# A change to a kernel

A Trainium2 kernel in raw Bass. Each change is traced through the code before it is run; then its result is given, and at the end why.

## The inputs

From the reference program:

~~~python
D_MODEL = 1024
BATCH = 1
SEQ = 1024
DEPTH = 1
DEC_BATCH = 8
DEC_SEQ = 8
PAST_LEN = 4096
PAGE_SIZE = 128
MLA_HEADS = 8
NOPE_DIM = 64
ROPE_DIM = 32
V_DIM = 64
Q_LORA = 384
KV_LORA = 256
MLA_WIDTH = MLA_HEADS * V_DIM
MLA_SCALE = (NOPE_DIM + ROPE_DIM) ** -0.5
ROPE_THETA = 10000.0
Q_BLOCK = 128
CONV_DIM = D_MODEL // 2
CONV_WIDTH = 3
MEM_LEN = 256
X_HEADS = 4
X_HEAD_DIM = 128
X_WIDTH = X_HEADS * X_HEAD_DIM
X_SCALE = X_HEAD_DIM ** -0.5
N_BRANCH = 3
NORM_EPS = 1e-6
DEEPNORM_ALPHA = (2 * DEPTH) ** 0.25
DEEPNORM_BETA = (8 * DEPTH) ** -0.25
NEG_INF = -1e30
SPLIT_SIZES = (Q_LORA, KV_LORA, ROPE_DIM, MLA_WIDTH,
               CONV_DIM, CONV_DIM, CONV_DIM, CONV_DIM,
               X_WIDTH, X_WIDTH, N_BRANCH * D_MODEL)
IN_COLS = int(sum(SPLIT_SIZES))
SPLIT_POINTS = tuple(int(v) for v in np.cumsum(SPLIT_SIZES)[:-1])
kernel_name = "hybrid_mla_shortconv_memxattn_step"
~~~

The reference program's inputs, by name, type and shape:

~~~text
x_prompt: float32 [1, 1024, 1024]
x_sample: float32 [8, 8, 1024]
mem_prompt: float32 [1, 256, 1024]
cache_ckv: float32 [1, 320, 128, 256]
cache_kr: float32 [1, 320, 128, 32]
cache_conv: float32 [1, 8, 2, 512]
cache_mem_k: float32 [1, 8, 256, 4, 128]
cache_mem_v: float32 [1, 8, 256, 4, 128]
page_table: int32 [8, 32]
w_in: float32 [1, 1024, 7328]
q_norm_g: float32 [1, 384]
kv_norm_g: float32 [1, 256]
w_uq: float32 [1, 384, 768]
w_uk: float32 [1, 256, 8, 64]
w_uv: float32 [1, 256, 8, 64]
conv_w: float32 [1, 3, 512]
w_mk: float32 [1, 1024, 512]
w_mv: float32 [1, 1024, 512]
w_p_mla: float32 [1, 512, 1024]
w_p_conv: float32 [1, 512, 1024]
w_p_x: float32 [1, 512, 1024]
w_o: float32 [1, 1024, 1024]
ln_g: float32 [1, 1024]
ln_b: float32 [1, 1024]
~~~

## The kernel

This version passes the check below. Parts that the changes do not touch are left out, as marked.

~~~python
from contextlib import ExitStack
import numpy as np
import concourse.bass as bass
from concourse import mybir
F32 = mybir.dt.float32
F32R = mybir.dt.float32r
I32 = mybir.dt.int32
ALU = mybir.AluOpType
ACT = mybir.ActivationFunctionType
AX = mybir.AxisListType.X
P = 128
BANK = 512
# ... lines 13 to 15 left out
SEQ, DECB, DECS, MEM = 1024, 8, 8, 256
CONV_W = 3
NS = DECB * DECS
T = SEQ + NS
NPT = SEQ // P
NT = NPT + 1
PAST, PAGE = 4096, 128
NPAGES = PAST // PAGE
H, NOPE, ROPE, VD = 8, 64, 32, 64
QK = NOPE + ROPE
HALF = ROPE // 2
QL, KVL = 384, 256
QT, CT = QL // P, KVL // P
MLAW, CONVD, XH, XD = H * VD, D // 2, 4, 128
XW = XH * XD
LAT = QL + KVL + ROPE
# ... lines 32 to 47 left out
PW = T // 4
# ... lines 49 to 53 left out
def f32(ap):
    return ap.bitcast(F32)
class Map:
    def __init__(self, nc, at):
        self.nc, self.at = nc, at
    def __call__(self, name, shape, dt=F32):
        n = 4
        for s in shape[1:]:
            n *= s
        t = self.nc.alloc_sbuf_tensor_at(name, shape, dt, offset=self.at)
        self.at += (n + 31) // 32 * 32
        return t
def project_latents(nc, ps, a, k, at):
# ... lines 67 to 91 left out
    uqh, uql, kvh, kvl = k["uqh"], k["uql"], k["kvh"], k["kvl"]
# ... lines 93 to 99 left out
    tok, kr = k["tok"], k["kr"]
# ... lines 101 to 111 left out
    with ExitStack() as c:
        sem = lambda n: k["sem"]("p1_" + n)
# ... lines 114 to 121 left out
        turned, xh_done, xl_done = sem("turned"), sem("xh_done"), sem("xl_done")
        wh_done, wl_done = sem("wh_done"), sem("wl_done")
        lat_done, squared, kept = sem("lat_done"), sem("squared"), sem("kept")
# ... lines 125 to 129 left out
        def _(sp):
# ... lines 131 to 139 left out
            def t_store(n):
                z, _ = t_set(n)
                kt, pp, cols = t_place(n)
                cols = slice(pp * PW + cols.start, pp * PW + cols.stop)
# ... lines 144 to 146 left out
            def b_store(n):
                blk, part, pp = n // 4, n // 2 % 2, n % 2
                kh, th = ((0, 0), (1, 0), (1, 1))[blk]
                tiles = -((2 * pp + th + 1) * -PW // P)
                sp.wait_ge((xh_done, xl_done)[part], tiles)
# ... lines 152 to 154 left out
            def x_dma(i):
                if i >= 2:
                    sp.wait_ge(turned, i - 1)
# ... lines 158 to 178 left out
            sp.wait_ge(turned, NT)
            sp.dma_start(gq[:, :], a["q_norm_g"][0].rearrange("(t p) -> p t", p=P),
                         allow_slow_non_contiguous=True).then_inc(got, 16)
            sp.dma_start(gkv[:, :], a["kv_norm_g"].broadcast_to([P, KVL])).then_inc(got, 16)
# ... lines 183 to 198 left out
        def _(pe):
            pe.wait_ge(consts, 16)
            def turn(i):
# ... lines 202 to 209 left out
                last.then_inc(turned, 1)
            def latents(i):
# ... lines 212 to 215 left out
                if i >= 2:
                    pe.wait_ge(kept, i - 1)
# ... lines 218 to 248 left out
        def _(act):
            def x_hi(i):
                r = rows(i)
                act.wait_ge(turned, i + 1)
                src = ps[:, 2 * (i % 2):2 * (i % 2) + 2, :].rearrange("p b (j w) -> p (b j) w", w=P)
                nc.scalar.activation(xh[:, :, i * P:i * P + r], src[:, :, 0:r], ACT.Copy).then_inc(xh_done, 1)
            def w_hi(u):
                hi, _, t = halves(u)
                act.wait_ge(w_got[u % RAW], 16 * (u // RAW + 1))
                nc.scalar.activation(hi[:, t, :], wr[:, u % RAW, 0:width(u)], ACT.Copy).then_inc(wh_done, 1)
            def squares(i):
                r = rows(i)
                act.wait_ge(kept, i + 1)
# ... lines 262 to 286 left out
            for j in range(2):
                nc.scalar.activation(kvh[:, j], k["ukv"][:, j], ACT.Copy).then_inc(kv_split, 1)
# ... lines 289 to 301 left out
        def _(dve):
# ... lines 303 to 307 left out
            def x_lo(i):
# ... lines 309 to 312 left out
                dve.tensor_tensor(xl[:, :, tok], src[:, :, 0:r], f32(xh[:, :, tok]), ALU.subtract).then_inc(xl_done, 1)
            def make(n):
                z, again = t_set(n)
                kt, pp, cols = t_place(n)
# ... lines 317 to 327 left out
                dve.tensor_tensor(f[:, 0:2, :], f[:, 1:4:2, :], f[:, 0:2, :], ALU.subtract).then_inc(t_step, 1)
                dve.wait_ge(t_step, 4 * n + 2)
                dve.tensor_tensor(f[:, 3, :], f[:, 3, :], f[:, 0, :], ALU.subtract).then_inc(t_step, 1)
                dve.wait_ge(t_step, 4 * n + 3)
                dve.tensor_tensor(f[:, 2, :], f[:, 2, :], f[:, 3, :], ALU.subtract).then_inc(t_step, 1)
# ... lines 333 to 338 left out
            for i in range(NT):
# ... lines 340 to 342 left out
                dve.tensor_copy(k["tok"][0:r, i, QL:LAT], ps[0:r, b + 1, 0:LAT - QL]).then_inc(kept, 1)
# ... lines 344 to 377 left out
            raw = tok[:, :, QL + KVL:LAT]
            for tt, r in ((slice(0, NPT), P), (slice(NPT, NT), NS)):
                dve.tensor_tensor(krt[0:r, tt], raw[0:r, tt], k["cos"][0:r, tt], ALU.mult)
                dve.tensor_tensor(krs[0:r, tt, 0:HALF], raw[0:r, tt, HALF:ROPE], k["sin"][0:r, tt, 0:HALF], ALU.mult)
                dve.tensor_tensor(krs[0:r, tt, HALF:ROPE], raw[0:r, tt, 0:HALF], k["sin"][0:r, tt, HALF:ROPE],
                                  ALU.mult).then_inc(kr_step, 1)
            dve.wait_ge(kr_step, 2)
            dve.tensor_tensor(kr[:, 0:NPT], krt[:, 0:NPT], krs[:, 0:NPT], ALU.add)
            dve.tensor_tensor(kr[0:NS, NPT], krt[0:NS, NPT], krs[0:NS, NPT], ALU.add)
# ... lines 387 to 390 left out
            dve.tensor_copy(k["cn"][:, :], tok[0:NS, NPT, QL:QL + KVL])
            make(NGR // 2 + 7)
        @block.gpsimd
        def _(pool):
            for u in range(NW):
                hi, lo, t = halves(u)
                pool.wait_ge(wh_done, u + 1)
                mine = slice(0, CUT if u < KT else XW)
                nc.gpsimd.tensor_tensor(lo[:, t, mine], wr[:, u % RAW, mine], f32(hi[:, t, mine]), ALU.subtract
                                        ).then_inc(wl_done, 1)
            pool.wait_ge(lat_done, NT)
            for j in range(2):
                pool.wait_ge(kv_split, j + 1)
                nc.gpsimd.tensor_tensor(kvl[:, j], k["ukv"][:, j], f32(kvh[:, j]), ALU.subtract).then_inc(kv_low, 1)
HEAD_PARTS = (2, 0, 3, 1)
# ... lines 406 to 415 stand in the diff
    k["split"] = qh, ql, kh, kl
    k["split_at"] = k["qkv_at"] + 2 * 4 * 2 * (QT + CT) * P
    assert m.at <= k["top"] - 4 * 3 * P
    order = [NPT] + list(range(NPT))
    LAST = NPT
    with ExitStack() as c:
        sem = lambda n: k["sem"]("p2_" + n)
        out = k["stored"][0]
# ... lines 424 to 437 stand in the diff
                         tok[:, 0:NPT, QL:QL + KVL]).then_inc(out, 16)
            sp.dma_start(a["new_ckv_s"][0].rearrange("b s c -> (b s) c"),
                         tok[0:NS, NPT, QL:QL + KVL]).then_inc(out, 16)
            sp.dma_start(a["new_kr_p"][0, 0].rearrange("(t p) c -> p t c", p=P), kr[:, 0:NPT, :]).then_inc(out, 16)
            sp.dma_start(a["new_kr_s"][0].rearrange("b s c -> (b s) c"), kr[0:NS, NPT, :]).then_inc(out, 16)
            sp.wait_ge(out, 64)
        @block.tensor
        def _(pe):
            def turn(p):
                i = order[p]
# ... lines 448 to 451 left out
                for t in range(QT + CT):
                    at_ = (2 * s, t * P) if t < QT else (2 * s + 1, (t - QT) * P)
                    last = pe.transpose(ps[:, at_[0], at_[1]:at_[1] + r], tok[0:r, i, t * P:(t + 1) * P],
                                        k["ident"][0:r, 0:r])
                if i == NPT:
                    last = pe.transpose(ps[0:ROPE, 2 * s + 1, CT * P:CT * P + r], kr[0:r, i, :], k["ident"][0:r, 0:r])
                last.then_inc(turned, 1)
            def queries(p):
                r, s = rows(order[p]), p % 2
# ... lines 461 to 463 left out
                    pe.wait_ge(q_kept, p)
                for half in range(2):
                    cols = slice(half * 4 * QK, (half + 1) * 4 * QK)
                    for t in range(QT):
                        for n, (x, w) in enumerate(((ch, uqh), (ch, uql), (cl, uqh))):
# ... lines 469 to 510 stand in the diff
                i = order[p]
                r, s = rows(i), p % 2
# ... lines 513 to 525 stand in the diff
            def keep_q(p):
                i = order[p]
                r = rows(i)
                act.wait_ge(q_done, p + 1)
                for half in range(2):
                    cols = slice(half * 4 * QK, (half + 1) * 4 * QK)
# ... lines 532 to 541 stand in the diff
                                     ACT.Copy).then_inc(v_kept, 1)
# ... lines 543 to 565 stand in the diff
                r, s = rows(order[p]), p % 2
# ... lines 567 to 579 stand in the diff
                r = rows(i)
                dve.wait_ge(q_kept, p + 1)
                if p:
                    dve.wait_ge(q_rope, 2 * p)
                qr = (k["q"][:, i, :] if i < NPT else k["q_s"][:, :]).rearrange("p (h n) -> p h n", n=QK)[:, :, NOPE:QK]
                cos = k["cos"][0:r, i, :].unsqueeze(1).broadcast_to([r, H, ROPE])
                sin = k["sin"][0:r, i, :].unsqueeze(1).broadcast_to([r, H, ROPE])
                dve.tensor_tensor(t1[0:r], qr, cos, ALU.mult)
                dve.tensor_tensor(t2[0:r, :, 0:HALF], qr[:, :, HALF:ROPE], sin[:, :, 0:HALF], ALU.mult)
# ... lines 589 to 611 stand in the diff
def prompt_attention(nc, ps, a, k, at):
    m = Map(nc, k["y_at"])
    k["w_mk"] = m("p4_w_mk", [P, KT, XW])
    k["mem"] = Map(nc, k["top"])("p4_mem", [P, MEM // P, D])
    m = Map(nc, at)
    qh, ql, kh, kl = k["split"]
    PR, PT, LAG = 8, 4, 3
    QB = 2 * P
    pr = m("p3_pr", [P, PR, SEQ])
    pt = m("p3_pt", [P, PT, BANK])
    low = m("p3_low", [VD, 2, QB])
    caus_r, id_r = k["caus_r"], k["id_r"]
    nmax, tot, rec = m("p3_nmax", [P, PR]), m("p3_tot", [P, PR]), m("p3_rec", [P, PR])
    assert m.at <= k["split_at"]
    blocks = [(h, j) for h in range(H) for j in BLOCKS]
    NB = len(blocks)
# ... lines 628 to 630 left out
    def turns(g):
        h = g // 4 + 1
        return [("turn", h, part) for part in ((1,), (2, 3), (0,), ())[g % 4]] if g < NB and h < H else []
    PAIRS = [[((0, 0), (0, 1)), ((0, 2), (0, 3))], [((1, 0), (2, 0))], [((2, 1), (2, 2))], [((3, 0), (3, 1))]]
    def pairs(g):
        if not 0 <= g < NB:
            return []
# ... lines 638 to 649 stand in the diff
        h, j = blocks[g]
        both = [(2 * m, 0), (2 * m, 1), (2 * m + 1, 0), (2 * m + 1, 1)]
        return both if m < j else [both[0], both[1], both[3]]
    with ExitStack() as c:
        sem = lambda n: k["sem"]("p3_" + n)
        turned, hi_done, lo_done = sem("turned"), sem("hi_done"), sem("lo_done")
# ... lines 656 to 658 left out
        mem_in, w_mk_in = sem("mem_in"), sem("w_mk_in")
        block = c.enter_context(nc.Block())
        def wait_out(eng, item):
            if item[0] == "turn":
                eng.wait_ge(lo_done, turn_no[item] + 1)
            else:
# ... lines 665 to 673 stand in the diff
        @block.sync
        def _(sp):
            sp.dma_start(k["mem"][:, :, :], a["mem_prompt"][0].rearrange("(t p) d -> p t d", p=P)).then_inc(mem_in, 16)
            sp.dma_start(k["w_mk"][:, :, :], a["w_mk"][0].rearrange("(t p) n -> p t n", p=P)).then_inc(w_mk_in, 16)
            sp.wait_ge(mem_in, 16)
            sp.wait_ge(w_mk_in, 16)
        @block.tensor
        def _(pe):
            def turn(item):
                _, n, part = item
                p = place[item]
                if p >= 2:
# ... lines 686 to 692 stand in the diff
                _, g, m = item
                p = place[item]
                wait_out(pe, ring[p - 2])
                if m == 0:
                    pe.wait_ge(normed, 2 * g + 2)
                for x, (kt, e) in enumerate(members(item)):
                    last = pe.transpose(ps[:, 4 + p % 2, x * P:(x + 1) * P],
                                        pr[:, (2 * g + e) % PR, kt * P:(kt + 1) * P], k["ident"][:, :])
                last.then_inc(turned, 1)
            def scores(n):
                h, i = units[n]
                s, b = h % 2, 2 * (n % 2)
                if h and n % NPT == 0:
                    pe.wait_ge(lo_done, 4 * h - 1)
                elif h and n % NPT == 2:
# ... lines 708 to 710 left out
                q = slice(i * P, (i + 1) * P)
                for ck in range(i // 4 + 1):
                    k0, kn = ck * BANK, min(BANK, (i + 1) * P - ck * BANK)
                    diag = ck == i // 4
                    for j, (x, w) in enumerate(((qh, kh), (qh, kl), (ql, kh))):
# ... lines 716 to 720 left out
            def values(item):
                _, g, m = item
                h, j = blocks[g]
                c = chunk_no[item]
                wait_out(pe, item)
                if m == 0 and g >= 2:
                    pe.wait_ge(y_done, g - 1)
                on = dict(start=(m == 0), stop=(m == j))
                pe.matmul(ps[0:VD, 6 + g % 2, 0:QB], k["v"][:, 2 * m, h, :], pt[:, c % PT, 0:QB], **on)
                q0 = 0 if m < j else P
                last = pe.matmul(ps[VD:2 * VD, 6 + g % 2, q0:QB], k["v"][:, 2 * m + 1, h, :],
                                 pt[:, c % PT, QB:2 * QB - q0], **on)
                last.then_inc(valued, 1)
            behind = []
            for g in range(NB + LAG):
                if g < NB:
# ... lines 737 to 743 stand in the diff
                        turn_probs(item)
# ... lines 745 to 751 stand in the diff
                    behind = pair
            for item in behind:
                values(item)
# ... lines 755 to 761 stand in the diff
                nc.scalar.activation(hi, src, ACT.Copy).then_inc(hi_done, 1)
            def keep(item):
                c = chunk_no[item]
                act.wait_ge(turned, place[item] + 1)
                if c >= PT:
                    act.wait_ge(valued, c - PT + 1)
                src, dst = chunk_ends(item)
                nc.scalar.activation(dst, src, ACT.Copy).then_inc(pt_act, 1)
            def exp(n):
                w, b = (units[n][1] + 1) * P, 2 * (n % 2)
                act.wait_ge(maxed, n + 1)
                if n >= PR:
                    act.wait_ge(turned, block_end[(n - PR) // 2])
# ... lines 775 to 778 left out
            def keep_low(g):
# ... lines 780 to 783 left out
                nc.scalar.activation(low[:, g % 2, q0:QB], ps[VD:2 * VD, 6 + g % 2, q0:QB], ACT.Copy).then_inc(low_done, 1)
            for g in range(NB + LAG + 1):
# ... lines 786 to 799 left out
        def _(dve):
            def lower(item):
                dve.wait_ge(hi_done, turn_no[item] + 1)
                src, hi, lo = turn_ends(item)
                dve.tensor_tensor(lo, src, f32(hi), ALU.subtract).then_inc(lo_done, 1)
            def keep(item):
                c = chunk_no[item]
                dve.wait_ge(turned, place[item] + 1)
# ... lines 808 to 857 left out
G = NPAGES // 4
NG = DECB * G
S, LAG, AHEAD, NAT, NSC, RAWR, IN_FLIGHT = 4, G, 6, G + 11, G + 4, 8, 4
# ... lines 861 to 919 left out
def cross_prompt(nc, ps, a, k, at, e, clear_old):
# ... lines 921 to 926 left out
    kT = m("p4_kT", [P, XH, MEM])
    PR = 4
# ... lines 929 to 940 left out
    with ExitStack() as c:
        sem = lambda n: k["sem"]("p4_" + n)
# ... lines 943 to 946 left out
        turned, kv_done, kv_kept = sem("turned"), sem("kv_done"), sem("kv_kept")
# ... lines 948 to 955 left out
        def _(sp):
            sp.dma_start(e["pages"][:, :], a["page_table"].rearrange("(o b) n -> o (b n)", o=1)
                         .broadcast_to((P, DECB * NPAGES))).then_inc(pages_in, 16)
# ... lines 959 to 970 left out
            sp.wait_ge(q_stored, 16 * 4 * CT)
# ... lines 972 to 979 left out
        def _(pe):
            for t in range(KT):
# ... lines 982 to 984 left out
                if t % 2:
                    last.then_inc(turned, 1)
            def memory(kind, low, chunks):
                for t in chunks:
                    if t % 2 == 0:
                        pe.wait_ge(ml_done, 4 if kind else t // 2 + 1)
                    pe.wait_ge(low, t + 1)
# ... lines 992 to 1033 left out
            def turn_probs(n):
                pair = n // 2
                pe.wait_ge(normed, n + 1)
                if n % 2 == 0 and pair >= 2:
                    pe.wait_ge(pt_done, pair - 1)
# ... lines 1039 to 1042 left out
            def values(f):
                _, h = units[4 * f]
                if f == 0:
                    pe.wait_ge(kv_kept, 4)
                pe.wait_ge(pt_done, 2 * f + 2)
                if f >= 2:
                    pe.wait_ge(y_kept, f - 1)
                for j in range(MT):
                    last = pe.matmul(ps[:, 5 + f % 2, :], mkv[:, 1, j, h * P:(h + 1) * P], pt[:, f % 2, j, :],
                                     start=(j == 0), stop=(j == MT - 1))
                last.then_inc(o_done, 1)
# ... lines 1054 to 1061 left out
        def _(act):
            def mem_high(z):
                act.wait_ge(turned, z + 1)
                nc.scalar.activation(memTh[:, 2 * z:2 * z + 2, :], ps[:, z, :].rearrange("p (t w) -> p t w", w=MEM),
                                     ACT.Copy).then_inc(mh_done, 1)
            def w_high(kind, t):
                nc.scalar.activation(wh[:, kind, t, :], w[kind][:, t, :], ACT.Copy).then_inc(wh_done, 1)
# ... lines 1069 to 1077 left out
            for j in range(MT):
                act.wait_ge(kv_done, MT + j + 1)
                nc.scalar.activation(mkv[:, 1, j, :], ps[:, KV_BANK[1][j], :], ACT.Copy).then_inc(kv_kept, 1)
# ... lines 1081 to 1087 left out
            def keep_probs(pair):
                f = pair // 2
                act.wait_ge(p_turned, 2 * pair + 2)
                if f >= 2:
                    act.wait_ge(o_done, f - 1)
                nc.scalar.activation(pt[:, f % 2, :, pair % 2 * 2 * P:(pair % 2 + 1) * 2 * P],
                                     ps[:, 3 + pair % 2, :].rearrange("p (j w) -> p j w", w=2 * P),
                                     ACT.Copy).then_inc(pt_done, 1)
            def keep_y(f):
                i, h = units[4 * f]
                act.wait_ge(o_done, f + 1)
                nc.scalar.activation(k["y_x"][:, h, i * P:i * P + BANK], ps[:, 5 + f % 2, :], ACT.Copy).then_inc(y_kept, 1)
# ... lines 1100 to 1107 left out
        def _(dve):
            by_seq = lambda x: x.rearrange("p b (h w) -> p h b w", w=DECS)
            def mem_low(z):
                dve.wait_ge(mh_done, z + 1)
                cols = slice(2 * z, 2 * z + 2)
                dve.tensor_tensor(memTl[:, cols, :], ps[:, z, :].rearrange("p (t w) -> p t w", w=MEM),
                                  f32(memTh[:, cols, :]), ALU.subtract).then_inc(ml_done, 1)
            def w_low(t):
                dve.wait_ge(wh_done, t + 1)
                dve.tensor_tensor(wl[:, 0, t, :], w[0][:, t, :], f32(wh[:, 0, t, :]), ALU.subtract).then_inc(wk_low, 1)
# ... lines 1118 to 1172 left out
        def _(pool):
            clear_old()
            for t in range(KT):
                pool.wait_ge(wh_done, KT + t + 1)
                nc.gpsimd.tensor_tensor(wl[:, 1, t, :], w[1][:, t, :], f32(wh[:, 1, t, :]), ALU.subtract).then_inc(wv_low, 1)
# ... lines 1178 to 1183 left out
X_AT = {(T4, 1): 0, (T4, 0): 1, (B22, 1): 2, (B22, 0): 3, (T2, 1): 4, (B21, 0): 5, (B21, 1): 6, (T3, 0): 7,
# ... lines 1185 to 1187 left out
T_ORDER = (T1, T2, T3, T4)
X_BLOCK = 4 * KH * 2 * PW
def load_mem(sp, a, kv, b, done):
    for j, name in enumerate(("cache_mem_k", "cache_mem_v")):
        sp.dma_start(kv[:, j], a[name][0, b].rearrange("(t p) h d -> p t (h d)", p=P)).then_inc(done, 16)
def load_x(sp, k, late, blk, part):
    sp.dma_start(f32(late["x"][blk][part][:, :, :]), k["x_kept"][blk][part]).then_inc(late["x_in"][blk], 16)
def split_high(nc, act, e, n):
    blk = T_ORDER[n]
    hi, lo = e["x"][blk]
    act.wait_ge(e["x_in"][blk], e["x_all"][blk])
    nc.scalar.activation(hi[:, :, :], f32(lo[:, :, :]), ACT.Copy).then_inc(e["t_high"], 1)
def split_low(dve, e, n):
    hi, lo = e["x"][T_ORDER[n]]
    dve.wait_ge(e["t_high"], n + 1)
    dve.tensor_tensor(lo[:, :, :], f32(lo[:, :, :]), f32(hi[:, :, :]), ALU.subtract).then_inc(e["t_low"], 1)
def late_space(nc, k, e, at, dec_at):
# ... lines 1205 to 1217 left out
    x_in = [k["sem"](f"p7_x_in{z}") for z in range(3)]
# ... lines 1219 to 1221 left out
    def x_free(blk, part):
        lo = x_at + X_AT[blk, part] * X_BLOCK
# ... lines 1224 to 1229 left out
def decode_attention(nc, ps, a, k, at, e, late, clear_old):
    R = H * DECS
    HK = BANK // 2
    NB = KVL // 32
# ... lines 1234 to 1236 left out
    kT, rT = e["kT"], e["rT"]
# ... lines 1238 to 1253 left out
    with ExitStack() as c:
        sem = lambda n: k["sem"]("p5_" + n)
# ... lines 1256 to 1265 left out
        item = lambda b, g: b * (G + 1) + g
# ... lines 1267 to 1289 left out
        def _(pe):
# ... lines 1291 to 1304 left out
            def scores(n, part):
                b, new = n // G, n % G == G - S
                x = key_slot(n)
                cols = lambda i, f: ps[f * R:(f + 1) * R, i, 0:S * 64].rearrange("p (x w a) -> p x a w", x=S, a=2)
# ... lines 1309 to 1341 left out
            def values(n):
                b, g = n // G, n % G
                pe.wait_ge(pt_done, n // 2 + 1)
                to, held = acc(b), probs_at(n - n % 2)[1]
                if g == 0:
                    pe.wait_ge(side_kept, b + 1)
                    if 0 < b < DECB - 1:
                        pe.wait_ge(o_normed, b)
                    pe.matmul(ps[0:R, to, 0:KVL], ptn[:, b % 2, :], k["cn"][:, :], start=True, stop=False)
                for f in range(2):
                    for e in range(2):
                        last = pe.matmul(ps[e * R:(e + 1) * R, to, 0:KVL], held[:, n % 2, f, e * R:(e + 1) * R],
                                         raw_c[:, n % NAT, 2 * e + f, :], start=(g == 0 and f == 0 and e == 1),
                                         stop=(g == G - 1 and f == 1))
                last.then_inc(pv_done, 1)
            def pair(p):
# ... lines 1358 to 1396 left out
        def _(act):
# ... lines 1398 to 1404 left out
            def probs(p):
                bank, held = probs_at(p)
# ... lines 1407 to 1409 left out
                nc.scalar.activation(held.rearrange("p g f w -> p (g f w)"), ps[:, bank, :],
                                     ACT.Copy).then_inc(pt_done, 1)
# ... lines 1412 to 1424 left out
            i, h, bank = k["y_x_rest"]
# ... lines 1426 to 1444 left out
        def _(dve):
            def keys(n):
                if n >= 2 * S:
                    dve.wait_ge(scored, (n - 2 * S) // S + 1)
                turn_key_group(dve, e, n)
                turn_key_group(dve, e, n + 1)
                turn_rotary(dve, e, n).then_inc(keys_done, 1)
# ... lines 1452 to 1489 left out
            def probs(p):
                bank, held = probs_at(p)
# ... lines 1492 to 1679 left out
def cross_decode(nc, ps, a, k, at, e):
# ... lines 1681 to 1686 left out
    R = P // XH
    kv_late = m("p6_kv", [P, DECB - FIRST, 2, MT, XW])
    kT = m("p6_kT", [P, 2, XH, MEM])
# ... lines 1690 to 1701 left out
    with ExitStack() as c:
        sem = lambda n: k["sem"]("p6_" + n)
# ... lines 1704 to 1731 left out
        def _(pe):
            def turn(b):
# ... lines 1734 to 1758 left out
            def values(b):
                pe.wait_ge(pt_done, b + 1)
                if b:
                    pe.wait_ge(o_kept, b)
                for j in range(MT):
                    for h in range(XH):
                        last = pe.matmul(ps[h * R:(h + 1) * R, 6, 0:XD], pt[:, b % 2, j, h * R:(h + 1) * R],
                                         kv(b)[:, 1, j, h * XD:(h + 1) * XD], start=(j == 0), stop=(j == MT - 1),
                                         tile_position=(0, h * R))
                last.then_inc(o_done, 1)
# ... lines 1769 to 1787 left out
        def _(act):
            def keys(b):
                act.wait_ge(k_turned, b + 1)
                if b >= 2:
                    act.wait_ge(scored, b - 1)
                nc.scalar.activation(kT[:, b % 2, 2:4, :].rearrange("p h w -> p (h w)"), ps[:, 2 * (b % 2) + 1, :],
                                     ACT.Copy).then_inc(kt_high, 1)
# ... lines 1795 to 1801 left out
            def keep_probs(b):
# ... lines 1803 to 1805 left out
                nc.scalar.activation(pt[:, b % 2, :, :].rearrange("p j w -> p (j w)"), ps[:, 5, 0:MT * P],
                                     ACT.Copy).then_inc(pt_done, 1)
# ... lines 1808 to 1821 left out
        def _(dve):
            def keys(b):
                dve.wait_ge(k_turned, b + 1)
                if b >= 2:
                    dve.wait_ge(scored, b - 1)
                dve.tensor_copy(kT[:, b % 2, 0:2, :].rearrange("p h w -> p (h w)"), ps[:, 2 * (b % 2), :]
                                ).then_inc(kt_low, 1)
# ... lines 1829 to 1846 left out
            def keep_y(b):
                dve.wait_ge(o_turned, b + 1)
                src = ps[:, 7, 0:P].rearrange("p (h w) -> p h w", w=R)
                dve.tensor_copy(k["y_x"][:, :, SEQ + b * DECS:SEQ + (b + 1) * DECS], src[:, :, 0:DECS]).then_inc(y_kept, 1)
# ... lines 1851 to 1860 left out
def merge(nc, ps, a, k, e):
# ... lines 1862 to 1876 left out
    ring = slabs("p7_ring", ring_at, [P, T])
# ... lines 1878 to 1904 left out
    CHAIN = (0, 1, 0, 2, 0, 1, 0)
    STARTS = (A11, S1, A12)
    def banks(g, chain):
        lo = (2 * (g % 2), 4, 6)[chain]
# ... lines 1909 to 1913 left out
    def cols(ap, half):
# ... lines 1915 to 1921 left out
    with ExitStack() as c:
        sem = lambda n: k["sem"]("p7_" + n)
        w_hi, w_lo = e["w_hi"], e["w_lo"]
        prod_done = sem("prod_done")
        kept = {0: sem("s1_kept"), 1: sem("p5_kept"), 2: sem("u2_kept")}
# ... lines 1927 to 1969 left out
        def _(sp):
            def store_gate(g, o):
# ... lines 1972 to 1978 left out
                sp.dma_start(cols(k["g_kept"][br, d + tile], half), slots[:, s % RST]).then_inc(g_out[s % RST], 16)
# ... lines 1980 to 1982 left out
            def load_gate(p):
# ... lines 1984 to 1988 left out
                if bi < 2:
# ... lines 1990 to 1993 left out
                    sp.dma_start(ring[p % 4][:, :], k["g_kept"][BRANCHES[bi], d]).then_inc(ring_in[p % 4], 16)
# ... lines 1995 to 2045 left out
            sp.dma_start(g_b[:, :], a["ln_g"].broadcast_to([P, D])).then_inc(ln_in, 16)
            sp.dma_start(b_b[:, :], a["ln_b"].broadcast_to([P, D])).then_inc(ln_in, 16)
            for part, half in two:
                sp.dma_start(g_two[part, :], a["ln_g"][:, half].broadcast_to([NS, BANK])).then_inc(ln_in, 16)
                sp.dma_start(b_two[part, :], a["ln_b"][:, half].broadcast_to([NS, BANK])).then_inc(ln_in, 16)
# ... lines 2051 to 2082 left out
        def _(pe):
            def product(g, i):
# ... lines 2085 to 2094 left out
                elif i == S2:
                    pe.wait_ge(kept[0], g + 1)
                elif i == A12 and g:
                    pe.wait_ge(added[0], g)
                elif i == S3:
                    pe.wait_ge(kept[2], g + 1)
                elif i == S4:
                    pe.wait_ge(kept[1], g + 1)
# ... lines 2103 to 2107 left out
                lo = banks(g, CHAIN[i]).start
# ... lines 2109 to 2177 left out
        def _(act):
            def keep(g, i):
                if g:
                    act.wait_ge(added[(0, 1, 2)[i]], g)
                nc.scalar.activation(temp[i][:, :, :], sums(g, CHAIN[i]), ACT.Copy).then_inc(kept[i], 1)
# ... lines 2183 to 2198 left out
            def u_high(bi, j):
# ... lines 2200 to 2208 left out
                nc.scalar.activation(uh[bi % 2][j][:, :], u_src[bi][:, j, :], ACT.Copy).then_inc(uh_done, 1)
            def w_o_high(t):
                act.wait_ge(raw_o_in[t % 2], 16 * (t // 2 + 1))
                act.wait_ge(piece_done, 2 * NP * KT)
                nc.scalar.activation(oh[t][:, :], raw_o[t % 2][:, :], ACT.Copy).then_inc(oh_done, 1)
# ... lines 2214 to 2232 left out
            for p in range(NJ):
# ... lines 2234 to 2237 left out
                if p >= 2 * KT:
# ... lines 2239 to 2241 left out
                    nc.scalar.activation(mh[:, d, :], stage[:, d % 2, :], ACT.Copy).then_inc(mh_done, 1)
# ... lines 2243 to 2256 left out
        def _(dve):
            def add(g, o):
                chain, i, part = ((2, A12, 0), (0, S3, 1), (1, S4, 2))[o]
                dve.wait_ge(prod_done, NPROD * g + i + 1)
                dve.wait_ge(kept[part], g + 1)
# ... lines 2262 to 2330 left out
            def w_o_low(t):
# ... lines 2332 to 2334 left out
                dve.tensor_tensor(ol[t][:, :], raw_o[t % 2][:, :], f32(oh[t][:, :]), ALU.subtract).then_inc(ol_done, 1)
            def m_low(d):
                dve.wait_ge(mh_done, d + 1)
                dve.tensor_tensor(ml[d][:, :], stage[:, d % 2, :], f32(mh[:, d, :]), ALU.subtract).then_inc(ml_done, 1)
# ... lines 2339 to 2436 left out
            for i in range(NT):
# ... lines 2438 to 2464 left out
                dve.scalar_tensor_tensor(out=h, in0=h, scalar=mv[0:r, s, 0:1], in1=g_w[0:r, :],
                                         op0=ALU.subtract, op1=ALU.mult).then_inc(scaled, 1)
# ... lines 2467 to 2469 left out
def hybrid_step(nc, a):
    with ExitStack() as c:
        ps = c.enter_context(nc.psum_tensor("ps", [P, 8, BANK], F32))
        keep = Map(nc, (nc.sbuf_base + 63) // 32 * 32)
        sems = []
        def sem(name):
            sems.append(nc.alloc_semaphore(name=name))
            return sems[-1]
# ... lines 2478 to 2488 left out
        k["q_kept"] = nc.dram_tensor("q_kept", [DECB, 32, KVL // 32, H * DECS], F32).ap()
        small = keep.at
        k |= {"ssq": keep("ssq", [P, NT, 2]), "q_s": keep("q_s", [NS, H * QK]), "qx_s": keep("qx_s", [P, XH, NS])}
# ... lines 2492 to 2494 left out
        k["y_x"], k["y_mla"] = keep("y_x", [P, XH, T]), keep("y_mla", [P, H // 2, T])
        k["tok"] = early("tok", [P, NT, LAT])
        k["low"] = early.at
        k["high"] = keep.at
        k["top"] = TOP - 4 * (QT * H * QK + 2 * CT * H * VD)
        attn = Map(nc, keep.at)
        k["cos"], k["sin"] = attn("cos", [P, NT, ROPE]), attn("sin", [P, NT, ROPE])
        k["cnT"], k["krT"], k["cn"] = attn("cnT", [P, CT, NS]), attn("krT", [ROPE, NS]), attn("cn", [NS, KVL])
        decode_at = attn.at
        k["qx"] = attn("qx", [P, XH, SEQ])
        m = Map(nc, k["top"] - 4 * (3 * P))
        k["causal"] = m("causal", [P, P])
        k["caus_r"], k["id_r"] = m("caus_r", [P, P], F32R), m("id_r", [P, P], F32R)
# ... lines 2508 to 2514 stand in the diff
        old += sems
        k["dec_at"] = cross_at + 64 * 1024
        k["kv_at"], k["keys_at"] = decode_at + DEC_SPACE, decode_at
        k["q_rows_at"] = k["kv_at"] + 4 * KV_EARLY * 2 * (MEM // P) * XW
        early = decode_space(nc, k, k["dec_at"])
        before = len(sems)
# ... lines 2521 to 2528 left out
def tables():
    pos = np.zeros((NT, P), np.float32)
    pos[:NPT] = np.arange(SEQ, dtype=np.float32).reshape(NPT, P)
    pos[NPT, :NS] = np.tile(PAST + np.arange(DECS, dtype=np.float32), DECB)
    freq = np.float32(10000.0) ** (-np.arange(HALF, dtype=np.float32) * np.float32(2.0 / ROPE))
# ... lines 2534 to 2568 left out
~~~

## The check

Each version is built for the chip and then run in the instruction-level simulator with its race detector on. The run must end, and the outputs must be finite and agree with the reference within bounds. A version can fail by a data race, a semaphore race, a deadlock, NaN or inf, wrong values, a read of memory that it has not written, or a refusal by the build. The simulator fills memory that was never written with NaN and refuses most reads of bytes that still belong to an earlier tile.

## Change 1, to the kernel above

~~~diff
--- before.py
+++ after.py
@@ -406,10 +406,13 @@
 def make_qkv(nc, ps, a, k, at):
     uqh, uql, kvh, kvl, kr, tok = k["uqh"], k["uql"], k["kvh"], k["kvl"], k["kr"], k["tok"]
     assert at <= k["qkv_at"] - 4 * (2 * QT * H * QK + 4 * CT * H * VD)
-    m = Map(nc, k["qkv_at"])
-    ch, cl = m("p2_ch", [P, 2, QT + CT, P], F32R), m("p2_cl", [P, 2, QT + CT, P], F32R)
+    ch = Map(nc, at)("p2_ch", [P, 2, QT, P], F32R)
     m = Map(nc, k["qkv_low"])
     t1, t2 = m("p2_t1", [P, H, ROPE]), m("p2_t2", [P, H, ROPE])
+    cl = m("p2_cl", [P, 2, QT, P], F32R)
+    assert m.at <= k["high"]
+    gh, gl = k["gh"], Map(nc, k["qkv_at"])("p2_gl", [P, CT, SEQ], F32R)
+    kT = k["kT"]
     m = Map(nc, k["qkv_at"] + 2 * 4 * 2 * (QT + CT) * P)
     qh, ql = m("p3_qh", [QK, 2, SEQ], F32R), m("p3_ql", [QK, 2, SEQ], F32R)
     kh, kl = m("p3_kh", [QK, 2, SEQ], F32R), m("p3_kl", [QK, 2, SEQ], F32R)
@@ -424,14 +427,21 @@
         turned, ch_done, cl_done = sem("turned"), sem("ch_done"), sem("cl_done")
         q_done, k_done, v_done = sem("q_done"), sem("k_done"), sem("v_done")
         q_kept, k_kept, v_kept = sem("q_kept"), sem("k_kept"), sem("v_kept")
-        q_rope, k_rope = sem("q_rope"), sem("k_rope")
+        q_rope = sem("q_rope")
         h_turned, h_high, h_low = sem("h_turned"), sem("h_high"), sem("h_low")
+        first_high, first_low = sem("first_high"), sem("first_low")
         block = c.enter_context(nc.Block())
         def head_ends(n):
             part = HEAD_PARTS[n]
-            hi, lo = (qh, ql) if part < 2 else (kh, kl)
             cols = slice((part % 2) * BANK, (part % 2 + 1) * BANK)
-            return ps[0:QK, (2, 3, 0, 1)[n], :], hi[:, 0, cols], lo[:, 0, cols]
+            bank = (2, 3, 0, 1)[n]
+            if part < 2:
+                return ps[0:QK, bank, :], [qh[:, 0, cols]], [ql[:, 0, cols]]
+            return (ps[0:ROPE, bank, :], [kh[NOPE:QK, s, cols] for s in range(2)],
+                    [kl[NOPE:QK, s, cols] for s in range(2)])
+        def key_ends(u):
+            cols = slice(u // 4 * BANK, (u // 4 + 1) * BANK)
+            return kT[:, u % 4, cols], kh[0:NOPE, 0, cols], kl[0:NOPE, 0, cols]
         @block.sync
         def _(sp):
             sp.dma_start(a["new_ckv_p"][0, 0].rearrange("(t p) c -> p t c", p=P),
@@ -469,42 +479,55 @@
                             last = pe.matmul(ps[0:r, 4 + half, 0:4 * QK], x[:, s, t, 0:r], w[:, t, cols],
                                              start=(t == 0 and n == 0), stop=(t == QT - 1 and n == 2))
                 last.then_inc(q_done, 1)
-            def latent_part(p, j, done, kept):
+            def values(p):
                 if p > 1:
-                    pe.wait_ge(kept, p - 1)
+                    pe.wait_ge(v_kept, p - 1)
+                tokens = slice((p - 1) * P, p * P)
                 for t in range(CT):
-                    for n, (x, w) in enumerate(((ch, kvh), (ch, kvl), (cl, kvh))):
-                        last = pe.matmul(ps[:, 6 + j, :], x[:, p % 2, QT + t, :], w[:, j, t, :],
+                    for n, (x, w) in enumerate(((gh, kvh), (gh, kvl), (gl, kvh))):
+                        last = pe.matmul(ps[:, 7, :], x[:, t, tokens], w[:, 1, t, :],
                                          start=(t == 0 and n == 0), stop=(t == CT - 1 and n == 2))
-                last.then_inc(done, 1)
+                last.then_inc(v_done, 1)
+            def keys(u):
+                if u:
+                    pe.wait_ge(k_kept, u)
+                if u == 1 or u == 5:
+                    pe.wait_ge(first_low, u // 4 + 1)
+                tokens = slice(u // 4 * BANK, (u // 4 + 1) * BANK)
+                pair = slice(u % 4 * P, (u % 4 + 1) * P)
+                for t in range(CT):
+                    for n, (w, x) in enumerate(((kvh, gh), (kvl, gh), (kvh, gl))):
+                        last = pe.matmul(ps[:, 6, :], w[:, 0, t, pair], x[:, t, tokens],
+                                         start=(t == 0 and n == 0), stop=(t == CT - 1 and n == 2))
+                last.then_inc(k_done, 1)
             def head_turn(n):
                 part = HEAD_PARTS[n]
                 tiles = range(part % 2 * 4, part % 2 * 4 + 4)
                 if part < 2:
                     pe.wait_ge(q_rope, 2 * (tiles[-1] + 2))
-                else:
-                    pe.wait_ge(k_rope, tiles[-1] + 1)
-                    pe.wait_ge(k_kept, tiles[-1] + 1)
                 for x, i in enumerate(tiles):
-                    src = k["q"][:, i, 0:QK] if part < 2 else k["k"][:, i, 0, :]
+                    src = k["q"][:, i, 0:QK] if part < 2 else kr[:, i, :]
                     last = pe.transpose(head_ends(n)[0][:, x * P:(x + 1) * P], src, k["ident"][:, :])
                 last.then_inc(h_turned, 1)
             turn(0)
             for p in range(LAST):
                 turn(p + 1)
                 queries(p)
-                if p:
-                    latent_part(p, 0, k_done, k_kept)
+                if p >= 4:
+                    keys(p - 4)
                 if 0 < p < LAST - 1:
-                    latent_part(p, 1, v_done, v_kept)
+                    values(p)
             head_turn(0)
             head_turn(1)
             queries(LAST)
-            latent_part(LAST, 0, k_done, k_kept)
-            latent_part(LAST - 1, 1, v_done, v_kept)
+            keys(4)
+            values(LAST - 1)
+            keys(5)
             head_turn(2)
             head_turn(3)
-            latent_part(LAST, 1, v_done, v_kept)
+            keys(6)
+            values(LAST)
+            keys(7)
         @block.scalar
         def _(act):
             def hi(p):
@@ -513,13 +536,12 @@
                 act.wait_ge(turned, p + 1)
                 if p >= 2:
                     act.wait_ge(q_done, p - 1)
-                if p >= 3:
-                    act.wait_ge(v_done, p - 2)
                 c0 = ps[:, 2 * s, 0:QT * P].rearrange("p (t w) -> p t w", w=P)
                 c1 = ps[:, 2 * s + 1, 0:CT * P].rearrange("p (t w) -> p t w", w=P)
-                nc.scalar.activation(ch[:, s, 0:QT, 0:r], c0[:, :, 0:r], ACT.Copy)
-                last = nc.scalar.activation(ch[:, s, QT:QT + CT, 0:r], c1[:, :, 0:r], ACT.Copy)
-                if i == NPT:
+                last = nc.scalar.activation(ch[:, s, :, 0:r], c0[:, :, 0:r], ACT.Copy)
+                if i < NPT:
+                    last = nc.scalar.activation(gh[:, :, i * P:(i + 1) * P], c1, ACT.Copy)
+                else:
                     nc.scalar.activation(k["cnT"][:, :, :], c1[:, :, 0:r], ACT.Copy)
                     last = nc.scalar.activation(k["krT"][:, :], ps[0:ROPE, 2 * s + 1, CT * P:CT * P + r], ACT.Copy)
                 last.then_inc(ch_done, 1)
@@ -532,10 +554,12 @@
                     last = nc.scalar.activation(k["q"][:, i, cols] if i < NPT else k["q_s"][:, cols],
                                                 ps[0:r, 4 + half, 0:4 * QK], ACT.Copy, scale=MLA_SCALE)
                 last.then_inc(q_kept, 1)
-            def keep_k(p):
-                act.wait_ge(k_done, p)
-                nc.scalar.activation(k["k"][:, order[p], :, 0:NOPE], ps[:, 6, :].rearrange("p (h n) -> p h n", n=NOPE),
-                                     ACT.Copy).then_inc(k_kept, 1)
+            def keep_k(u):
+                act.wait_ge(k_done, u + 1)
+                raw, high, _ = key_ends(u)
+                if u % 4 == 0:
+                    nc.scalar.activation(high, ps[0:NOPE, 6, :], ACT.Copy).then_inc(first_high, 1)
+                nc.scalar.activation(raw, ps[:, 6, :], ACT.Copy).then_inc(k_kept, 1)
             def keep_v(p):
                 act.wait_ge(v_done, p)
                 nc.scalar.activation(k["v"][:, order[p], :, :], ps[:, 7, :].rearrange("p (h n) -> p h n", n=VD),
@@ -543,23 +567,28 @@
             def head_high(n):
                 act.wait_ge(h_turned, n + 1)
                 src, high, _ = head_ends(n)
-                nc.scalar.activation(high, src, ACT.Copy).then_inc(h_high, 1)
+                for to in high:
+                    last = nc.scalar.activation(to, src, ACT.Copy)
+                last.then_inc(h_high, 1)
             hi(0)
             for p in range(LAST):
                 hi(p + 1)
                 keep_q(p)
-                if p:
-                    keep_k(p)
+                if p >= 4:
+                    keep_k(p - 4)
                 if 0 < p < LAST - 1:
                     keep_v(p)
             head_high(0)
             head_high(1)
             keep_q(LAST)
-            keep_k(LAST)
+            keep_k(4)
             keep_v(LAST - 1)
+            keep_k(5)
             head_high(2)
             head_high(3)
+            keep_k(6)
             keep_v(LAST)
+            keep_k(7)
         @block.vector
         def _(dve):
             def lo(p):
@@ -567,13 +596,12 @@
                 dve.wait_ge(ch_done, p + 1)
                 if p >= 2:
                     dve.wait_ge(q_done, p - 1)
-                if p >= 3:
-                    dve.wait_ge(v_done, p - 2)
                 c0 = ps[:, 2 * s, 0:QT * P].rearrange("p (t w) -> p t w", w=P)
                 c1 = ps[:, 2 * s + 1, 0:CT * P].rearrange("p (t w) -> p t w", w=P)
-                dve.tensor_tensor(cl[:, s, 0:QT, 0:r], c0[:, :, 0:r], f32(ch[:, s, 0:QT, 0:r]), ALU.subtract)
-                last = dve.tensor_tensor(cl[:, s, QT:QT + CT, 0:r], c1[:, :, 0:r], f32(ch[:, s, QT:QT + CT, 0:r]),
-                                         ALU.subtract)
+                last = dve.tensor_tensor(cl[:, s, :, 0:r], c0[:, :, 0:r], f32(ch[:, s, :, 0:r]), ALU.subtract)
+                if p:
+                    tokens = slice((p - 1) * P, p * P)
+                    last = dve.tensor_tensor(gl[:, :, tokens], c1, f32(gh[:, :, tokens]), ALU.subtract)
                 last.then_inc(cl_done, 1)
             def rope(p):
                 i = order[p]
@@ -589,23 +617,26 @@
                 dve.tensor_tensor(t2[0:r, :, HALF:ROPE], qr[:, :, 0:HALF], sin[:, :, HALF:ROPE], ALU.mult).then_inc(q_rope, 1)
                 dve.wait_ge(q_rope, 2 * p + 1)
                 dve.tensor_tensor(qr, t1[0:r], t2[0:r], ALU.add).then_inc(q_rope, 1)
-            def key_rope(i):
-                dve.tensor_copy(k["k"][:, i, :, NOPE:QK], kr[:, i, :].unsqueeze(1).broadcast_to([P, H, ROPE])
-                                ).then_inc(k_rope, 1)
             def head_low(n):
                 dve.wait_ge(h_high, n + 1)
                 src, high, low = head_ends(n)
-                dve.tensor_tensor(low, src, f32(high), ALU.subtract).then_inc(h_low, 1)
+                for to, of in zip(low, high):
+                    last = dve.tensor_tensor(to, src, f32(of), ALU.subtract)
+                last.then_inc(h_low, 1)
+            def key_low(u):
+                dve.wait_ge(first_high, u // 4 + 1)
+                _, high, low = key_ends(u)
+                dve.tensor_tensor(low, ps[0:NOPE, 6, :], f32(high), ALU.subtract).then_inc(first_low, 1)
             lo(0)
             for p in range(LAST):
                 lo(p + 1)
                 rope(p)
-                if p:
-                    key_rope(order[p])
-            key_rope(order[LAST])
+                if p == 4:
+                    key_low(0)
             head_low(0)
             head_low(1)
             rope(LAST)
+            key_low(4)
             head_low(2)
             head_low(3)
 BLOCKS = [3, 0, 2, 1]
@@ -638,12 +669,13 @@
         return [[("chunk", g - g % 4 + b, m) for b, m in pair] for pair in PAIRS[g % 4]]
     def chunks(g):
         return [item for pair in pairs(g) for item in pair]
+    by_pe = lambda g: [item for item in turns(g) if item[2] < 2]
     ring = []
     for g in range(NB + LAG):
-        ring += chunks(g - LAG)[:2] + turns(g) + chunks(g - LAG)[2:]
+        ring += chunks(g - LAG)[:2] + by_pe(g) + chunks(g - LAG)[2:]
     place = {r: p for p, r in enumerate(ring)}
     chunk_no = {r: c for c, r in enumerate([r for r in ring if r[0] == "chunk"])}
-    turn_no = {r: c for c, r in enumerate([r for r in ring if r[0] == "turn"])}
+    turn_no = {r: c for c, r in enumerate([r for g in range(NB) for r in turns(g)])}
     block_end = [place[("chunk", g, j)] + 1 for g, (_, j) in enumerate(blocks)]
     def members(item):
         _, g, m = item
@@ -665,9 +697,11 @@
                 eng.wait_ge((pt_act, pt_dve)[chunk_no[item] % 2], chunk_no[item] // 2 + 1)
         def turn_ends(item):
             _, n, part = item
-            hi, lo = (qh, ql) if part < 2 else (kh, kl)
             cols = slice((part % 2) * BANK, (part % 2 + 1) * BANK)
-            return ps[0:QK, 4 + place[item] % 2, :], hi[:, n % 2, cols], lo[:, n % 2, cols]
+            if part < 2:
+                return ps[0:QK, 4 + place[item] % 2, :], qh[:, n % 2, cols], ql[:, n % 2, cols]
+            raw = k["kT"][n % 2 * NOPE:(n % 2 + 1) * NOPE, n // 2, cols]
+            return raw, kh[0:NOPE, n % 2, cols], kl[0:NOPE, n % 2, cols]
         def chunk_ends(item):
             w = len(members(item)) * P
             return ps[:, 4 + place[item] % 2, 0:w], pt[:, chunk_no[item] % PT, 0:w]
@@ -686,7 +720,7 @@
                     wait_out(pe, ring[p - 2])
                 for j in range(4):
                     i = (part % 2) * 4 + j
-                    src = k["q"][:, i, n * QK:(n + 1) * QK] if part < 2 else k["k"][:, i, n, :]
+                    src = k["q"][:, i, n * QK:(n + 1) * QK]
                     last = pe.transpose(ps[0:QK, 4 + p % 2, j * P:(j + 1) * P], src, k["ident"][:, :])
                 last.then_inc(turned, 1)
             def turn_probs(item):
@@ -737,7 +771,7 @@
                     scores(2 * g)
                 if not pairs(g - LAG):
                     scores(2 * g + 1)
-                    for item in turns(g):
+                    for item in by_pe(g):
                         turn(item)
                 for x, pair in enumerate(pairs(g - LAG)):
                     for item in pair:
@@ -745,7 +779,7 @@
                     if x == 0 and g < NB:
                         scores(2 * g + 1)
                     if x == 0:
-                        for item in turns(g):
+                        for item in by_pe(g):
                             turn(item)
                     for item in behind:
                         values(item)
@@ -755,7 +789,8 @@
         @block.scalar
         def _(act):
             def high(item):
-                act.wait_ge(turned, place[item] + 1)
+                if item[2] < 2:
+                    act.wait_ge(turned, place[item] + 1)
                 if item[1] >= 2:
                     act.wait_ge(scored, (item[1] - 1) * NPT)
                 src, hi, _ = turn_ends(item)
@@ -2508,7 +2543,8 @@
         project_latents(nc, ps, a, k, attn.at)
         cross_at = attn.at
         k["q"] = attn("q", [P, NPT, H * QK])
-        k["k"] = attn("k", [P, NPT, H, QK])
+        k["kT"] = attn("kT", [P, H // 2, SEQ])
+        k["gh"] = attn("gh", [P, CT, SEQ], F32R)
         k["v"] = attn("v", [P, NPT, H, VD])
         make_qkv(nc, ps, a, k, attn.at)
         prompt_attention(nc, ps, a, k, attn.at)
~~~

### Trace

1. Hunks in order.
- make_qkv head: `ch` moves to `at`, `cl` to the `qkv_low` map, both [P,2,QT,P]. New `gh`, `gl` [P,CT,SEQ] F32R and `kT`.
- Semaphores: `k_rope` goes; `first_high` and `first_low` come. `head_ends` for parts 2 and 3 gives `ps[0:ROPE]` and both slots of `kh`/`kl[NOPE:QK]`. New `key_ends`.
- PE: `latent_part` becomes `values(p)` (bank 7) and `keys(u)` (bank 6, u = 0..7). `head_turn` transposes `kr`.
- ACT: `hi` drops the `v_done` wait and writes `gh`; `keep_k(u)` copies bank 6 to `kh` and `kT`; `head_high` loops.
- DVE: `lo` drops the `v_done` wait and writes `gl`; `key_rope` goes; `key_low` comes.
- prompt_attention: key turns leave `ring`; `turn_ends` reads `kT` from SBUF; `high` skips `turned` for key parts.
- hybrid_step: `k` [P,8,8,96] is replaced by `kT` and `gh`.

2. Space. Old `k`: 8·8·96·4 = 24576 bytes. `kT` 4·1024·4 = 16384 plus `gh` 2·1024·4 = 8192 makes 24576, so `attn.at` is unchanged. `gl` takes 8192 of the 2·4·2·5·128 = 10240 bytes below `qh`. `ch` takes 3072 bytes at `at`. Does it run into `uqh`? The assert gives `at <= qkv_at - 4*(4608+4096)`, the size of the four split weights, and promises no 3072 bytes of slack. The lines placing them are left out. The `cl` assert against `k["high"]` cannot be summed either, since `qkv_low` is not printed.

3. `gh`/`gl` indexing. `order = [8,0,...,7]`, so trip p ≥ 1 holds tile p-1. `hi(p)` writes `gh[:, :, i*P:(i+1)*P]` with i = p-1; `lo(p)` writes tokens (p-1)·128.. of `gl`; `values(p)` reads the same range. `lo` reads `gh` after `ch_done >= p+1`, which sits on the `gh` write itself. Each column range is written once, so the removed `v_done` waits guarded a slot reuse that no longer exists; `ch` and `cl` reuse keeps the `q_done >= p-1` wait.

4. Are `gl` writes ordered before PE reads? `keys(0)` at p = 4 needs tokens 0..511, written by `lo(1..4)`. It follows `queries(4)`, which reads `cl` slot 0 from `lo(4)`; its wait stands in lines 461 to 463, left out. `keys(4)` needs `lo(8)` and follows `queries(8)`. `values(p)` follows `queries(p)` likewise. The count on `cl_done` fires on the `gl` write, the last of `lo`.

5. Bank 6, PE writes against earlier readers. `keys(u)` waits `k_kept >= u`, which covers both ACT reads of the previous trip. DVE reads the bank only in `key_low(0)` and `key_low(4)`. `keys(1)`: `first_low >= 1`; `keys(5)`: `first_low >= 5//4+1 = 2`. The overwrite is held until DVE is done, on both occasions.

6. Bank 6, ACT read against DVE read. For u = 0, `keep_k` issues two activations:
`nc.scalar.activation(high, ps[0:NOPE, 6, :], ACT.Copy).then_inc(first_high, 1)`
`nc.scalar.activation(raw, ps[:, 6, :], ACT.Copy).then_inc(k_kept, 1)`
`key_low(0)` waits only `first_high >= 1` and then reads `ps[0:NOPE, 6, :]`. What keeps that DVE read apart from the second activation? The second activation has no wait on `first_low`. `key_low` has no wait on `k_kept`. The instructions before it on DVE are `lo(5)` (`ch_done >= 6`, `q_done >= 4`) and `rope(4)` (`q_kept >= 5`). `hi(5)` and `keep_q(4)` both come before `keep_k(0)` on ACT, so neither wait reaches past it. Once `first_high` becomes 1, ACT begins a read of partitions 0..127 of bank 6 and DVE is released to read partitions 0..63 of bank 6: quadrants 0 and 1 are shared. The Trainium skill, PSUM — Partial Sum Buffer, states that two engines on one bank × quadrant at once raise a collision, ScalarE read with VectorE read included, and that colliding readers mostly get wrong data. No line orders these two accesses in either direction.

7. The same pair at u = 4. DVE runs `rope(8)` (`q_kept >= 9`, from `keep_q(LAST)`, before `keep_k(4)`), then `key_low(4)` on `first_high >= 2`. The second activation of `keep_k(4)` again reads bank 6 unordered. Elsewhere the kernel has DVE wait on the last ACT read of a bank, as `lo` does on `ch_done`; here the increment sits on the first of two reads.

8. Head turns on banks 2, 3, 0, 1. `head_turn(0)` is part 2: it lost the `k_rope >= 4` and `k_kept >= 4` waits. It writes bank 2, last read by `hi(7)` and `lo(7)` (s = 1). It follows `queries(7)`, so it depends on the unprinted wait of step 4; the removed waits referred to trip 4 and never covered trip 7. `head_turn(2)` writes bank 0 after `queries(8)`. `kr` comes from the earlier block. In `head_high`, `h_high` is on the last of the two copies, and `head_low` waits for it, so ACT has left the bank before DVE enters.

9. Operands. `head_high` copies partitions 0..31 of PSUM to 64..95; both starts are multiples of 32. `head_low` takes one PSUM input and one SBUF input, which avoids the two-SBUF rule. In `lower` for key parts both inputs are now SBUF: for odd n, `raw` starts at partition 64 and `kh[0:NOPE]` at 0. The Trainium skill, VectorE: DVE Perf Modes, says the compiler back end refuses a `tensor_tensor` whose SBUF inputs start on different partitions (NCC_IBIR297). Head 1, part 2: `kT[64:128, 0, cols]` minus `kh[0:64, 1, cols]`. This is a candidate for a refusal at build, if the build of this check runs that comparison on this form; the Trainium skill does not say whether it does.

10. Deadlock. PE `keys(1)` at p = 5 needs `key_low(0)`, which needs `keep_k(0)`, which needs `keys(0)` at p = 4: all earlier. `keys(5)` needs `key_low(4)`, behind `head_low(0)`, `head_low(1)` and `rope(8)`, fed by `head_high(0..1)` and `keep_q(8)`, all before `keys(5)` on their queues. The chains point backwards only.

11. Attention. `turn_no` now follows `turns(g)` order (1, 2, 3, 0 per head), the order it had within the old ring, so `lo_done >= 4h-1` keeps its meaning. Head 2m+e sits at partitions 64e of `kT[:, m]`, matching `pair` of `keys`. The rope rows 64..95 of both slots are written once in make_qkv and shared by all heads. `high` keeps the `scored` wait for slot reuse. The ACT and DVE loops are left out.

12. Weighing. Two faults stand. The bank 6 pair of steps 6 and 7 is unordered on every schedule and is first met at trip p = 4 of make_qkv. The partition mismatch of step 9 would come earlier in time, as a refusal, but only if the build applies that back-end comparison, which the printed lines do not settle. The placement of `ch` and `cl` is open. The forecast is the PSUM bank conflict between `keep_k(0)` and `key_low(0)`, with a build refusal as the close second.

Verdict before the run: it fails with a data race (chance of passing: 7 in 100).

### Result

The version failed with a data race.

~~~text
PsumBankConflict: PSUM bank conflict (core 0): DVE READ(ps) and the earlier Activation READ(ps) both use PSUM bank 6, partitions 0-31, and nothing orders them: the earlier instruction is Activation instruction #90 and engine DVE is only synchronized with Activation instructions through #89.
Prior Instruction I-1996 : ACT Activation out=[dt.float32@kT_1548_set:[[4096, 128], [1, 512]]] in=[dt.float32@ps_set+3072:[[4096, 128], [1, 512]], 0, 1, 0] func=ActivationFunctionType.Copy  update:S[p2_k_kept]++1
Current Instruction I-2114 : DVE TensorTensor wait:S[p2_first_high]>=1 out=[dt.float32r@p3_kl_1559_set:[[2048, 64], [1, 512]]] in=[dt.float32@ps_set+3072:[[4096, 64], [1, 512]], dt.float32@p3_kh_1558_set:[[2048, 64], [1, 512]]] op=AluOpType.subtract  update:S[p2_first_low]++1
~~~

## Trying a fix

Step 6 found this fault. Activation #90, I-1996, is `keep_k(0)`'s copy into `kT`; DVE I-2114 is `key_low(0)`, released by #89 through `p2_first_high`. Step 7's u = 4 has the same slip. `key_low(u)` must also wait `k_kept >= u + 1`, after ACT's last read.

~~~diff
--- before.py
+++ after.py
@@ -626,4 +626,5 @@
             def key_low(u):
                 dve.wait_ge(first_high, u // 4 + 1)
+                dve.wait_ge(k_kept, u + 1)
                 _, high, low = key_ends(u)
                 dve.tensor_tensor(low, ps[0:NOPE, 6, :], f32(high), ALU.subtract).then_inc(first_low, 1)
~~~

Count 1, then 5, comes from the second bank 6 read, so both DVE reads follow ACT. `keys(1)` and `keys(5)` still wait on `first_low`, so no later `k_kept` increment can pass the new waits, and the chains point backwards. The build reached simulation, which weakens step 9's refusal. A hidden fault in `lower`, whose SBUF inputs for odd heads start in different quadrants, or in left-out loops remains the main risk. Chance of passing: 77 in 100.

The patched version passed the check.

The run confirms that the added `k_kept` wait clears the reported fault and that none shows behind it in the simulator; the patched version was not run on a chip. The patch cures: DVE now starts after the last ScalarE read, giving up only their overlap on bank 6. A wait on `first_low` before the `raw` copy at u = 0 and 4 could serve too, untested. The `first_high` wait is now redundant. The u = 4 wait was not tested alone.

## Why change 1 failed

The deciding rule stands in the Trainium skill, PSUM — Partial Sum Buffer: two engines on one bank × quadrant must be ordered, reads included. That page reports status 1004 and mostly wrong data for colliding readers, so a chip is harmed whenever the reads overlap. Before the change only `keep_k` read bank 6 in `make_qkv`, and it read it once, so no second reader needed ordering.

The patched version keeps the trace's second suspect: `lower` subtracts SBUF inputs starting at partitions 64 and 0 for odd heads. The Trainium skill, VectorE: DVE Perf Modes, says the back end refuses that (NCC_IBIR297) and that it can hang trn2 together with a later VectorE instruction whose second SBUF read falls in the same quadrant, when that instruction has no wait on it, no explicit DRAIN instruction stands between them and neither it nor one between them is held; this build accepted it, and nothing printed shows whether the build ran that comparison. On a chip: not run.

The trace in hindsight. Step 6 decided it, naming the exact pair, and it holds.

The result settles step 9's doubt for this check: both versions built, so of step 12's "Two faults stand" only the bank 6 pair fails it. The patched version also closes, for the simulator, the placement of `ch` and `cl` (step 2), the ordering of `gl` writes before `keys` and `values` (step 4) and the bank reuse in `head_turn` (step 8), all of which rested on left-out lines. Step 11 rested on unprinted ScalarE and VectorE loops. Step 7's pair at u = 4 follows from the code but is not reported.

To carry over. When a change gives one PSUM bank × quadrant accesses from two engines, check that every such pair is ordered one way or the other, reads included. One way is that the semaphore that releases the second engine counts the first engine's last access before it, another that each later access of the first engine waits for the second engine's. After changing the order of those reads, recheck that the wait before the next matmul into the bank still covers every reader.
